# A change to a kernel

A Trainium2 kernel in Tile for eight cores. Each change is traced through the code before it is run; then its result is given, and at the end why.

## The inputs

From the reference program:

~~~python
D_MODEL = 1024
BATCH = 1
SEQ = 512
DEPTH = 1
N_MEM = 256
D_MIX = D_MODEL
D_HGRN = D_MIX // 2
D_POOL = D_MIX - D_HGRN
HGRN_HEADS = 4
HGRN_HEAD_DIM = D_HGRN // HGRN_HEADS
CHUNK = 64
POOL_WINDOWS = (2, 4, 8, 16)
POOL_GROUPS = len(POOL_WINDOWS)
POOL_GROUP_DIM = D_POOL // POOL_GROUPS
D_IN_PROJ = 4 * D_HGRN + D_POOL
D_FF = ((8 * D_MODEL // 3 + 255) // 256) * 256
XA_HEADS = 4
XA_HEAD_DIM = D_MODEL // XA_HEADS
ALPHA = (2.0 * DEPTH) ** 0.25
BETA = (8.0 * DEPTH) ** -0.25
LN_EPS = 1e-5
RMS_EPS = 1e-6
kernel_name = "hymba_hgrn2_pool_macaron_deepnorm"
_drawn_inputs = setup_float32
def setup_float32(seed: int = 0) -> dict:
    key = jax.random.key(0)
    ks = jax.random.split(key, 26)
    L = DEPTH
    nrm = lambda k, shape, scale: jax.random.normal(k, shape, jnp.float32) * scale
    return {
        "x": nrm(ks[0], (BATCH, SEQ, D_MODEL), 1.0),
        "mem": nrm(ks[1], (BATCH, N_MEM, D_MODEL), 1.0),
        "w_ffn1_in": nrm(ks[2], (L, D_MODEL, 2 * D_FF), D_MODEL ** -0.5),
        "w_ffn1_out": nrm(ks[3], (L, D_FF, D_MODEL), BETA * D_FF ** -0.5),
        "ln1_g": 1.0 + nrm(ks[4], (L, D_MODEL), 0.02),
        "ln1_b": nrm(ks[5], (L, D_MODEL), 0.02),
        "w_mix_in": nrm(ks[6], (L, D_MODEL, D_IN_PROJ), D_MODEL ** -0.5),
        "hgrn_lb": nrm(ks[7], (L + 1, D_HGRN), 0.5),
        "hgrn_gnorm": 1.0 + nrm(ks[8], (L, HGRN_HEAD_DIM), 0.02),
        "pool_w": nrm(ks[9], (L, POOL_GROUPS, POOL_GROUP_DIM, POOL_GROUP_DIM), POOL_GROUP_DIM ** -0.5),
        "pool_scale": 1.0 + nrm(ks[10], (L, D_POOL), 0.1),
        "w_mix_out": nrm(ks[11], (L, D_MIX, D_MODEL), BETA * D_MIX ** -0.5),
        "ln2_g": 1.0 + nrm(ks[12], (L, D_MODEL), 0.02),
        "ln2_b": nrm(ks[13], (L, D_MODEL), 0.02),
        "xa_wq": nrm(ks[14], (L, D_MODEL, D_MODEL), D_MODEL ** -0.5),
        "xa_wk": nrm(ks[15], (L, D_MODEL, D_MODEL), D_MODEL ** -0.5),
        "xa_wv": nrm(ks[16], (L, D_MODEL, D_MODEL), BETA * D_MODEL ** -0.5),
        "xa_wo": nrm(ks[17], (L, D_MODEL, D_MODEL), BETA * D_MODEL ** -0.5),
        "ln3_g": 1.0 + nrm(ks[18], (L, D_MODEL), 0.02),
        "ln3_b": nrm(ks[19], (L, D_MODEL), 0.02),
        "w_ffn2_in": nrm(ks[20], (L, D_MODEL, 2 * D_FF), D_MODEL ** -0.5),
        "w_ffn2_out": nrm(ks[21], (L, D_FF, D_MODEL), BETA * D_FF ** -0.5),
        "ln4_g": 1.0 + nrm(ks[22], (L, D_MODEL), 0.02),
        "ln4_b": nrm(ks[23], (L, D_MODEL), 0.02),
    }
def setup_float32(seed=0):
    import zlib
    import numpy as np
    out = dict(_drawn_inputs(seed))
    spreads = {}
    factors = {'ln1_g': 2.789,
     'hgrn_lb': 5.199,
     'hgrn_gnorm': 22.901,
     'ln2_g': 2.862,
     'ln2_b': 2.712,
     'ln3_g': 2.884,
     'ln3_b': 2.806,
     'ln4_g': 7.951,
     'ln4_b': 8.21,
     'pool_scale': 3.48}
    for name, (base, spread) in spreads.items():
        noise = np.random.default_rng([zlib.crc32(name.encode()), seed]).standard_normal(out[name].shape)
        drawn = base * np.exp(spread * noise) if base else spread * noise
        out[name] = __import__('jax').numpy.asarray(drawn.astype(out[name].dtype))
    for name, factor in factors.items():
        out[name] = (out[name] * factor).astype(out[name].dtype)
    return out
def setup_inputs():
    return {k: jnp.asarray(v).astype(jnp.bfloat16) for k, v in setup_float32(0).items()}
~~~

## The kernel

This version passes the check below. Parts that the changes do not touch are left out, as marked.

~~~python
import numpy as np
import ml_dtypes
import concourse.bass as bass
from concourse import mybir
F32 = mybir.dt.float32
BF = mybir.dt.bfloat16
ACT = mybir.ActivationFunctionType
ALU = mybir.AluOpType
AX = mybir.AxisListType
G8 = [list(range(8))]
ALPHA = 2.0 ** 0.25
KT = [(0, 128), (128, 128), (256, 96)]
SMALL = [8, 4, 2, 1]
ROWS = 80
def input_shard_spec():
    c = ("core_a", "core_b", "hbm")
    h = ("core_a", "core_b")
    return {
        "w_ffn1_out": (None, c, None),
        "w_ffn2_out": (None, c, None),
        "hgrn_lb": (None, h),
        "pool_scale": (None, h),
        "pool_w": (None, h, None, None),
        "xa_wk": (None, None, h),
        "xa_wv": (None, None, h),
    }
def _level(n, m):
    s = np.arange(n)[:, None]
    t = np.arange(n)[None, :]
    tb = t % (2 * m)
    base = t - tb
    ref = base + m - 1
    fwd = (tb >= m) & (s > ref) & (s <= t)
    bwd = (tb < m) & (s > t) & (s <= ref)
    return (fwd | bwd).astype(np.float32)
def bc(ap, dim, n):
    shape = list(ap.shape)
    shape[dim] = n
    return ap.broadcast_to(shape)
# ... lines 40 to 59 left out
    per = []
# ... lines 61 to 63 left out
        def band(tile, off):
            tt = np.arange(128)[None, :] + 128 * tile
            ss = np.arange(128)[:, None] + 128 * (tile + off)
            b = ((tt - ss >= 0) & (tt - ss < w) & (ss >= 0)) / np.minimum(tt + 1, w)
            if off == 0:
                b = b - (tt == ss)
            return b.astype(np.float32)
# ... lines 71 to 73 left out
    per = np.stack(per).astype(ml_dtypes.bfloat16)
    return const, per
def kernel(tc, ins, outs):
# ... lines 77 to 80 left out
    NCONST = const_np.shape[1]
    ET = mybir.EngineType
# ... lines 83 to 87 left out
    ):
        def bank(shape=(128, 512), dt=F32):
            return ps.tile(list(shape), dt, tag="bank", name="bank")
        def mm(out, l, r, start, stop):
            return nc.tensor.matmul(out, l, r, start=start, stop=stop)
        def hold(later, earlier):
            tc.add_manual_dep(later.ins, earlier.ins.name,
                              mybir.DependencyInfo(mybir.DependencyClass.Sync, mybir.DependencyReason.DATA),
                              reason="keep the queue free for the exchanges")
        wz = sb.tile([128, 512], BF, name="wz")
# ... lines 98 to 101 left out
        scratch = ps1.tile([128, 512], F32, name="scratch")
        def warm(cols):
            while cols > 0:
                n = min(cols, 512)
                mm(scratch[:, 0:n], wz[:, 0:128], wz[:, 0:n], True, True)
                cols -= n
        load = nc.sync.dma_start
        const = sb.tile([128, NCONST], BF, name="const")
        nc.gpsimd.dma_start(out=const[:, 0:128], in_=const_d[:, 0:128])
        xbuf = sb.tile([128, 8, 1024], BF, name="xbuf", tag="xbuf")
        x_sb = [xbuf[:, t, :] for t in range(4)]
        xT = xbuf[:, 4:8, :].rearrange("p a b -> p (a b)").rearrange("p (k t) -> p k t", k=8)
        def load_x(t):
            load(out=x_sb[t], in_=ins["x"][0, 128 * t : 128 * t + 128, :])
        W = {}
        def alloc_w(i):
            W[i] = (sb.tile([128, 8, 352], BF, name=f"wg{i}", tag="wg"), sb.tile([128, 8, 352], BF, name=f"wu{i}", tag="wu"),
                    sb.tile([128, 3, 1024], BF, name=f"wo{i}", tag="wo"))
        alloc_w(1)
        def load_gu(i, k, n):
            wv = ins[f"w_ffn{i}_in"][0].rearrange("(k p) c -> p k c", p=128)
            return [load(out=W[i][q][:, k : k + n, :], in_=wv[:, k : k + n, bass.ds(pid_s * 352 + 2816 * q, 352)])
                    for q in range(2)]
        def load_wo(i):
            wo = ins[f"w_ffn{i}_out"]
            return [load(out=W[i][2][:, 0:2, :], in_=wo[0, 0:256, :].rearrange("(k p) c -> p k c", p=128)),
                    load(out=W[i][2][0:96, 2, :], in_=wo[0, 256:352, :])]
# ... lines 129 to 139 left out
        vec = sb.tile([ROWS, 128], BF, name="vec")
# ... lines 141 to 145 left out
        lbb = sb.tile([128, 2, 128], BF, name="lbb")
        for j in range(2):
            nc.gpsimd.dma_start(out=lbb[:, j, :], in_=bc(ins["hgrn_lb"][j : j + 1, :], 0, 128))
        wmix = sb.tile([128, 8, 8, 128], BF, name="wmix", tag="wmix")
        mv = ins["w_mix_in"][0].rearrange("(k p) c -> p k c", p=128)
        def load_mix(n):
            b = [1, 2, 4, 0, 3][n]
            return load(out=wmix[:, :, n, :], in_=mv[:, :, bass.ds((pid_s // 2) * 128 + b * 512, 128)])
        wk = sb.tile([128, 8, 256], BF, name="wk")
        wv_ = sb.tile([128, 8, 256], BF, name="wv")
        def load_xa(w, n):
            return load(out=w[:], in_=ins[n][0].rearrange("(k p) c -> p k c", p=128))
        mem_sb = sb.tile([128, 1024], BF, name="mem_sb")
        per = sb.tile([128, 640], BF, name="per")
        poolw = sb.tile([128, 128], BF, name="poolw")
        wmo = sb.tile([128, 2, 1024], BF, name="wmo")
        def cst(i, n=1):
            return const[:, i * 128 : (i + n) * 128]
        ident, ones, mean_m, hmean_m, prefix, suffix = (cst(i) for i in range(6))
        masks = const[:, 13 * 128 : 13 * 128 + 160]
        blk = const[:, 13 * 128 + 160 : 13 * 128 + 288]
        rows_m = const[:, 13 * 128 + 288 : 13 * 128 + 416]
        eps5 = sb.tile([128, 2], F32, name="eps5")
# ... lines 169 to 171 left out
        def transpose_x(ts):
            for k in (0, 4):
                for t in ts:
                    pt = bank((128, 4, 128), BF)
                    for i in range(4):
                        nc.tensor.transpose(pt[:, i, :], x_sb[t][:, (k + i) * 128 : (k + i + 1) * 128], ident)
                    copy = nc.vector.tensor_copy if t % 2 == 0 else nc.scalar.copy
                    copy(xT[:, k : k + 4, t * 128 : (t + 1) * 128], pt[:])
        cols = sb.tile([128, ROWS], F32, name="cols")
        FW = {(1, 0): 32, (1, 1): 32, (2, 0): 16, (2, 1): 16, (4, 0): 16, (4, 1): 32, (4, 2): 16}
        MB = {key_: 4 for key_ in FW}
        zrecv = {}
        for key_, w in MB.items():
            F = FW[key_]
            dims = [128, 8, F, w] if key_[0] == 4 else [128, 8, w, F]
            zrecv[key_] = [sb.tile(dims, BF, name=f"zr{key_[0]}_{key_[1]}_{j}") for j in range(8 // w)]
        hg1 = sb.tile([128, 2, 8, 256], BF, name="hg1")
        hg3 = [sb.tile([128, 8, 8 * FW[(4, j)]], BF, name=f"hg3_{j}") for j in range(3)]
        kv = sb.tile([128, 8, 512], BF, name="kv")
        og = [sb.tile([4 * FW[(4, j)], 8, 256], BF, name=f"og{j}") for j in range(3)]
        shared = [t[:] for z in zrecv.values() for t in z] + [hg1[:]] + [t[:] for t in hg3] + [kv[:]]
        shared += [t[:] for t in og]
        NS = sum(len(z) for z in zrecv.values()) + 4 + 1 + 3 + 3
        with tc.collective(replica_groups=G8, shared_outs=shared, sems=NS) as cc:
            sem = iter(cc.sems)
            def exchange(dst, src, **kw):
                s = next(sem)
                inc = cc.remote_dma_broadcast_einops(dst, src, remote_sem=s, **kw)
                cc.wait_inc(s, inc, acquire=[dst])
            def scatter(key_, j, cuts):
                w = MB[key_]
                F = FW[key_]
                x_first = key_[0] == 4
                snd = sb.tile([128, 8, w, F], BF, name=f"zs{key_[0]}_{key_[1]}_{j}", tag=f"zs{w}_{F}_{j}")
                r = None
                snd = snd[:]
                if x_first:
                    snd = snd.rearrange("p s w f -> p s (w f)").rearrange("p s (f w) -> p s f w", w=w)
                for src, m0 in cuts:
                    m = src.shape[1]
                    dst = snd[:, :, :, m0 : m0 + m] if x_first else snd[:, :, m0 : m0 + m, :]
                    if x_first:
                        dst = dst.rearrange("p s u m -> p m s u")
                    elif len(src.shape) == 5:
                        dst = dst.rearrange("p s m (a u) -> p m s a u", a=2)
                    else:
                        dst = dst.rearrange("p s m u -> p m s u")
                    if m == 1 and m0 % 2 or key_[0] == 2 and j == 1:
                        r = nc.vector.tensor_copy(dst, src)
                    else:
                        r = nc.scalar.copy(dst, src)
                exchange(zrecv[key_][j][:], snd, rearrange="R p S m f -> S p R m f")
                return r
            def newton(y, v, t):
                I32 = mybir.dt.int32
                nc.vector.tensor_scalar(out=t.bitcast(I32), in0=v.bitcast(I32), scalar1=1, scalar2=None,
                                        op0=ALU.logical_shift_right)
                nc.vector.tensor_scalar(out=y.bitcast(I32), in0=t.bitcast(I32), scalar1=-1.0,
                                        scalar2=float(0x5F3759DF), op0=ALU.mult, op1=ALU.add)
                for _ in range(2):
                    nc.vector.tensor_tensor(t, y, y, ALU.mult)
                    nc.vector.scalar_tensor_tensor(out=t, in0=t, scalar=-0.5, in1=v, op0=ALU.mult, op1=ALU.mult)
                    nc.vector.scalar_tensor_tensor(out=y, in0=t, scalar=1.5, in1=y, op0=ALU.add, op1=ALU.mult)
            def reduce_ln(n, c, resid, scale, ah=None, on_act=True):
                pair = n == 2
                F = 32 if pair else FW[(n, c)]
                zr, w = zrecv[(n, c)], MB[(n, c)]
                zz = sb.tile([128, 8, 2, F], BF, name=f"zz{n}{c}", tag=f"zz{c}")
                for j in range(8 // w):
                    acc = bank((128, w, F))
                    ms = slice(w * j, w * j + w)
                    for hf in range(2 if pair else 1):
                        rs = list(range(hf, 8, 2)) if pair else list(range(8))
                        dst = acc[:, :, 16 * hf : 16 * hf + 16] if pair else acc[:]
                        for i, r in enumerate(rs):
                            mm(dst, ident, zr[j][:, r, :, :], i == 0, i == len(rs) - 1)
                    zo, ai, ri = zz[:, ms, 0, :], acc[:], resid[:, ms]
                    if len(resid.shape) == 4:
                        zo, ai = (t.rearrange("p k (a u) -> p k a u", a=2) for t in (zo, ai))
                    nc.vector.scalar_tensor_tensor(out=zo, in0=ai, scalar=scale, in1=ri, op0=ALU.mult, op1=ALU.add)
                    nc.scalar.square(zz[:, ms, 1, :], zz[:, ms, 0, :])
                    if j < 8 // w - 1:
                        yield
                yield
                st = bank((128, 2, F))
                for k in range(8):
                    mm(st[:].rearrange("p a u -> p (a u)"), mean_m, zz[:, k].rearrange("p a u -> p (a u)"),
                       k == 0, k == 7)
                s4 = sb.tile([128, 4, F], F32, name=f"s4_{n}{c}", tag=f"s4{c}")
                zc = sb.tile([128, 8, F], F32, name=f"zc{n}{c}", tag=f"zc{c}")
                hn = hn2[:, :, 32 * c : 32 * c + 32] if pair else sb.tile([128, 8, F], BF, name=f"hn{n}{c}", tag=f"hn{c}")
                hns[(n, c)] = hn
                g = bc(cols[:, 16 * (n - 1) : 16 * (n - 1) + 8].unsqueeze(2), 2, F)
                b = bc(cols[:, 16 * (n - 1) + 8 : 16 * n].unsqueeze(2), 2, F)
                nc.scalar.square(s4[:, 0, :], st[:, 0, :])
                nc.vector.tensor_tensor(s4[:, 1, :], st[:, 1, :], s4[:, 0, :], ALU.subtract)
                y = s4[:, 2, :]
                last = None
                if on_act:
                    nc.vector.tensor_scalar(out=s4[:, 1, :], in0=s4[:, 1, :], scalar1=0.0, scalar2=None, op0=ALU.max)
                    nc.scalar.activation(y, s4[:, 1, :], ACT.Ln, bias=eps5[:, 0:1])
                    last = nc.scalar.activation(y, y, ACT.Exp, scale=-0.5)
                else:
                    nc.vector.tensor_scalar(out=s4[:, 1, :], in0=s4[:, 1, :], scalar1=0.0, scalar2=1e-5,
                                            op0=ALU.max, op1=ALU.add)
                    newton(y, s4[:, 1, :], s4[:, 3, :])
                if pair:
                    yield
                nc.vector.tensor_tensor(zc[:], zz[:, :, 0, :], bc(st[:, 0, :].unsqueeze(1), 1, 8), ALU.subtract)
                nc.vector.tensor_tensor(zc[:], zc[:], g, ALU.mult)
                yield
                np_ = 2 if n == 1 else 1
                for p in range(np_):
                    kw = 8 // np_
                    sl = slice(kw * p, kw * p + kw)
                    nc.vector.tensor_tensor(zc[:, sl, :], zc[:, sl, :], bc(y.unsqueeze(1), 1, kw), ALU.mult)
                    nc.vector.tensor_tensor(hn[:, sl, :], zc[:, sl, :], b[:, sl, :], ALU.add)
                    if n == 1:
                        dst = hg1[:, c, sl, :].rearrange("p k (j r u) -> p (k j) r u", j=2, u=16)
                        src = hn[:, sl, :].rearrange("p k (j u) -> p (k j) u", j=2)
                        exchange(dst, src, repeat="R p q u -> S p q R u")
                yield
                if n == 1:
                    nc.vector.tensor_scalar(out=ah, in0=hn[:], scalar1=ALPHA, scalar2=None, op0=ALU.mult)
            acts, hns = {}, {}
            hn2 = sb.tile([128, 8, 64], BF, name="hn2")
            def gate(n, c, i, m, g, u):
                a, sg = acts[(n, c)]
                r = nc.scalar.activation(sg[0:m, i, :], g, ACT.Silu)
                nc.vector.tensor_tensor(a[0:m, i, :], sg[0:m, i, :], u, ALU.mult)
                return r
            def alloc_act(n, c):
                N = 8 * FW[(n, c)]
                acts[(n, c)] = (sb.tile([128, 3, N], BF, name=f"act{n}{c}", tag=f"act{c}"),
                                sb.tile([128, 3, N], BF, name=f"sg{n}{c}", tag=f"sg{c}"))
            def gate_up_k(n, c, mov):
                wg, wu, _ = W[min(n, 2)]
                alloc_act(n, c)
                pg = [bank((128, 256)) for _ in KT]
                pu = [bank((128, 256)) for _ in KT]
                for k in range(8):
                    for i, (c0, m) in enumerate(KT):
                        mm(pg[i][0:m, :], wg[:, k, c0 : c0 + m], mov(k), k == 0, k == 7)
                        mm(pu[i][0:m, :], wu[:, k, c0 : c0 + m], mov(k), k == 0, k == 7)
                for i, (c0, m) in enumerate(KT):
                    gate(n, c, i, m, pg[i][0:m, :], pu[i][0:m, :])
            def gate_up_i(n, c, i, mov):
                if i == 0:
                    alloc_act(n, c)
                c0, m = KT[i]
                p = bank((128, 2, 8 * FW[(n, c)]))
                for q, w in enumerate(W[min(n, 2)][0:2]):
                    for k in range(8):
                        r = mov(k)
                        o = p[0:m, q, :]
                        if len(r.shape) == 3:
                            o = o.rearrange("p (r x) -> p r x", r=8)
                        mm(o, w[:, k, c0 : c0 + m], r, k == 0, k == 7)
                return gate(n, c, i, m, p[0:m, 0, :], p[0:m, 1, :])
            def down(n, c, hooks={}):
                wo = W[min(n, 2)][2]
                a = acts[(n, c)][0]
                w = MB[(n, c)]
                r = None
                F = FW[(n, c)]
                for j in range(8 // w):
                    cuts = []
                    mts = range(w * j, w * j + w) if n == 1 else range(j, 8, 2)
                    if F == 16:
                        pos = [bank((128, 1, 128)) for _ in mts]
                        for ks in ((0, 1), (2,)):
                            for q, mt in enumerate(mts):
                                for i in ks:
                                    m = KT[i][1]
                                    mm(pos[q][:, 0, :], wo[0:m, i, mt * 128 : (mt + 1) * 128], a[0:m, i, :], i == 0, i == 2)
                        cuts = [(po[:].rearrange("p m (s x) -> p m s x", s=8), q) for q, po in enumerate(pos)]
                    else:
                        for q, mt in enumerate(mts):
                            if q % 2 == 0:
                                po = bank((128, 2, 256))
                            for i, (c0, m) in enumerate(KT):
                                mm(po[:, q % 2, :], wo[0:m, i, mt * 128 : (mt + 1) * 128], a[0:m, i, :], i == 0, i == 2)
                            if q % 2:
                                o = po[:]
                                o = (o.rearrange("p m (j s u) -> p m s j u", j=2, u=16) if n == 1 else
                                     o.rearrange("p m (s x) -> p m s x", s=8))
                                cuts.append((o, q - 1))
                            if mt in hooks:
                                hooks[mt]()
                    r = scatter((n, c), j, cuts)
                    if F == 16 and j in hooks:
                        hooks[j]()
                return r
            def out_proj(n, c, w, act):
                for j in range(2):
                    po = bank((128, 4, 128))
                    for q in range(4):
                        mt = 4 * j + q
                        for i in range(2):
                            mm(po[:, q, :], w[:, i, mt * 128 : (mt + 1) * 128], act[i], i == 0, i == 1)
                    o = po[:].rearrange("p m (s u) -> p m s u", u=16)
                    r = scatter((n, c), j, [(o, 0)])
                return r
            def xmov(hf):
                return lambda k: xT[:, k, 256 * hf : 256 * hf + 256]
            load(out=mem_sb[:], in_=ins["mem"][0, bass.ds((pid_s % 2) * 128, 128), :])
            load_xa(wk, "xa_wk")
            load_mix(0)
            load_mix(1)
            EX = sb.tile([128, 4, 8, 128], BF, name="E")
            E, QL = EX[:, 0:2], EX[:, 2:4, 0:7]
            KL = sb.tile([128, 2, 8, 128], BF, name="KL")
            nc.vector.memset(QL[:, :, 0:3, :], 0.0)
            nc.vector.memset(KL[:, :, 0:3, :], 0.0)
            warm(2560)
            transpose_x((0, 1))
            gate_up_k(1, 0, xmov(0))
            transpose_x((2, 3))
            gate_up_i(1, 1, 0, xmov(1))
            hold1 = down(1, 0)
            hold(load_mix(2), hold1)
            load_xa(wv_, "xa_wv")
# ... lines 394 to 397 left out
            memT = sb.tile([128, 8, 128], BF, name="memT")
# ... lines 399 to 404 left out
            h0 = sb.tile([128, 8, 2, 32], BF, name="h0")
# ... lines 406 to 412 left out
            nc.tensor.transpose(pv[:, 0:68], vec[0:68, :], ident[0:68, 0:68])
            nc.vector.tensor_copy(cols[:, 0:68], pv[:, 0:68])
            ah1 = sb.tile([128, 8, 2, 2, 16], BF, name="ah1")
            ah2 = sb.tile([128, 8, 64], BF, name="ah2")
            lbt = sb.tile([128, 3, 128], F32, name="lbt")
            lb2 = bc(lbt[:, 1, :].unsqueeze(1), 1, 2)
            olb2 = bc(lbt[:, 2, :].unsqueeze(1), 1, 2)
            nc.vector.tensor_tensor(lbt[:, 0, :], lbb[:, 1, :], lbb[:, 0, :], ALU.subtract)
            nc.vector.tensor_scalar(out=lbt[:, 0, :], in0=lbt[:, 0, :], scalar1=40.0, scalar2=None, op0=ALU.min)
            def own(k, t0=0, nt=256):
                return hg1[:, bass.ds(th, 1), k, t0 : t0 + nt].rearrange("p h t -> p (h t)")
            def prev(k, t0=0, nt=256):
                return hg1[:, 0, k, t0 : t0 + nt]
            e = sb.tile([128, 4, 128], F32, name="e", tag="e")
            l2 = sb.tile([128, 4, 128], F32, name="l2", tag="l2")
            la = sb.tile([128, 4, 128], F32, name="la", tag="la")
            kk = sb.tile([128, 4, 128], F32, name="kk", tag="kk")
            lf = sb.tile([128, 4, 128], BF, name="lf")
            key = sb.tile([128, 4, 128], BF, name="key")
            iv = sb.tile([128, 4, 256], BF, name="iv")
            def forget_mm(p):
                src = own if p else prev
                pf = bank((128, 2, 128))
                for t in range(2):
                    for k in range(8):
                        mm(pf[:, t, :], src(k, 128 * t, 128), wmix[:, k, 0, :], k == 0, k == 7)
                return pf
            def forget_log(p, pf):
                sl = slice(2 * p, 2 * p + 2)
                first = nc.scalar.activation(e[:, sl, :], pf[:], ACT.Exp, scale=-1.0)
                nc.vector.tensor_scalar(out=e[:, sl, :], in0=e[:, sl, :], scalar1=1e18, scalar2=None, op0=ALU.min)
                nc.scalar.activation(l2[:, sl, :], e[:, sl, :], ACT.Ln, bias=1.0)
                nc.vector.tensor_tensor(la[:, sl, :], e[:, sl, :], lb2, ALU.mult)
                nc.scalar.activation(la[:, sl, :], la[:, sl, :], ACT.Ln, bias=1.0)
                nc.vector.tensor_tensor(kk[:, sl, :], e[:, sl, :], olb2, ALU.mult)
                nc.vector.tensor_tensor(lf[:, sl, :], la[:, sl, :], l2[:, sl, :], ALU.subtract)
                return first
            def forget_key(p):
                sl = slice(2 * p, 2 * p + 2)
                nc.scalar.activation(l2[:, sl, :], l2[:, sl, :], ACT.Exp, scale=-1.0)
                nc.vector.tensor_tensor(key[:, sl, :], kk[:, sl, :], l2[:, sl, :], ALU.mult)
            def values_mm(p):
                src = own if p else prev
                piv = bank((128, 2, 256))
                for t in range(2):
                    for k in range(8):
                        mm(piv[:, t, :], src(k, 128 * t, 128), wmix[:, k, 1:3, :].rearrange("p n c -> p (n c)"),
                           k == 0, k == 7)
                return piv
            S0 = sb.tile([128, 128], BF, name="S0")
            gate_up_i(1, 1, 2, xmov(1))
            ln0 = reduce_ln(1, 0, h0[:, :, 0, :], 0.5, ah1[:, :, 0].rearrange("p k j u -> p k (j u)"), False)
            next(ln0, None)
            next(ln0, None)
            nc.scalar.preload_act_table_set("natural_log_exp_and_others")
            down(1, 1, {1: lambda: next(ln0)})
            nc.scalar.activation(lbt[:, 0, :], lbt[:, 0, :], ACT.Exp)
            nc.scalar.activation(lbt[:, 1, :], lbt[:, 0, :], ACT.Ln, bias=1.0)
            nc.scalar.activation(lbt[:, 1, :], lbt[:, 1, :], ACT.Exp, scale=-1.0)
            next(ln0, None)
            kvs = sb.tile([128, 512], BF, name="kvs")
            pk = bank((128, 2, 128))
# ... lines 475 to 479 left out
            ln1 = reduce_ln(1, 1, h0[:, :, 1, :], 0.5, ah1[:, :, 1].rearrange("p k j u -> p k (j u)"))
            next(ln1)
            next(ln1)
            pvv = bank((128, 256))
            for k in range(8):
                mm(pvv[:], memT[:, k, :], wv_[:, k, :], k == 0, k == 7)
            next(ln1)
            next(ln1)
            next(ln0, None)
            pf = forget_mm(0)
            forget_log(0, pf)
# ... lines 491 to 493 left out
            exchange(kv[:], kvs[:], repeat="R p f -> S p R f")
            next(ln1, None)
            flag = sb.tile([128, 1], F32, name="flag")
            nc.vector.tensor_copy(flag[:], per[:, 512:513])
            warm(600)
            pf = forget_mm(1)
            gate2 = forget_log(1, pf)
            hold(load(out=wmo[:, 0, :], in_=ins["w_mix_out"][0, bass.ds((pid_s // 2) * 128, 128), :]), gate2)
            load(out=wmo[:, 1, :], in_=ins["w_mix_out"][0, bass.ds((pid_s // 2) * 128 + 512, 128), :])
            wq = sb.tile([128, 8, 1024], BF, name="wq", tag="xbuf")
            for k in range(0, 8, 2):
                load(out=wq[:, k : k + 2, :], in_=ins["xa_wq"][0, 128 * k : 128 * k + 256, :].rearrange("(k p) c -> p k c", p=128))
            qg = sb.tile([128, 2, 256], F32, name="qg")
            sqg = sb.tile([128, 2, 256], BF, name="sqg")
            pqg = [bank((128, 256)) for _ in range(2)]
            def qg_mm(n):
                for k in range(8):
                    mm(pqg[n][:], wmix[:, k, 3 + n, :], own(k), k == 0, k == 7)
                nc.scalar.activation(qg[:, n], pqg[n][:], ACT.Exp, scale=-1.0)
            def cap(n):
                nc.vector.tensor_scalar(out=qg[:, n], in0=qg[:, n], scalar1=1e18, scalar2=None, op0=ALU.min)
            def sig(n):
                nc.scalar.activation(qg[:, n], qg[:, n], ACT.Ln, bias=1.0)
                nc.scalar.activation(qg[:, n], qg[:, n], ACT.Exp, scale=-1.0)
            def gated(n):
                nc.vector.tensor_tensor(sqg[:, n], pqg[n][:], qg[:, n], ALU.mult)
            qs = sqg[:, 0, :]
            def exponents(j):
                pa, pb = bank((128, 4, 128)), bank((128, 4, 128))
                mm(pa[:].rearrange("p a b -> p (a b)"), lf[:, 2 + j, :], cst(6, 4), True, True)
                mm(pb[:, 0:3, :].rearrange("p a b -> p (a b)"), lf[:, 2 + j, :], cst(10, 3), True, True)
                mm(pb[:, 3, :], lf[:, 2 + j, :], suffix if j == 0 else prefix, True, True)
                nc.scalar.activation(E[:, j, 0:4, :], pa[:], ACT.Exp)
                nc.scalar.activation(E[:, j, 4:8, :], pb[:], ACT.Exp)
            def own_values(t):
                piv = bank((128, 256))
                for k in range(8):
                    mm(piv[:], own(k, 128 * t, 128), wmix[:, k, 1:3, :].rearrange("p n c -> p (n c)"), k == 0, k == 7)
                nc.scalar.copy(iv[:, 2 + t, :], piv[:])
# ... lines 533 to 542 left out
            esf = sb.tile([128, 2, 128], BF, name="esf")
            ksf = sb.tile([128, 2, 128], BF, name="ksf")
            nc.scalar.activation(esf[:], psf[:], ACT.Exp)
            nc.vector.tensor_tensor(ksf[:], key[:, 0:2, :], esf[:], ALU.mult)
            exponents(0)
            pkt = bank((128, 2, 128), BF)
            kkm = sb.tile([128, 2, 128], BF, name="kkm")
# ... lines 550 to 558 left out
            Ep = sb.tile([128, 256], BF, name="Ep")
# ... lines 560 to 574 left out
            ST = [sb.tile([128, 128], BF, name=f"ST{j}") for j in range(3)]
            q128 = sb.tile([128, 128], BF, name="q128")
            k128 = sb.tile([128, 128], BF, name="k128")
            qp = sb.tile([128, 256], BF, name="qp")
            osq = sb.tile([128, 256], BF, name="osq")
            o1 = sb.tile([128, 256], F32, name="o1")
            rr = sb.tile([128, 256], F32, name="rr")
            om = sb.tile([128, 256], BF, name="om")
            Sm = sb.tile([128, 2, 5, 32], BF, name="Sm")
            Sd = sb.tile([128, 2, 32], BF, name="Sd")
            Sx = sb.tile([128, 2, 128], BF, name="Sx")
            pl = sb.tile([128, 256], BF, name="pl")
            pm = sb.tile([128, 256], BF, name="pm")
# ... lines 588 to 604 left out
            def mix_out(j):
                js = slice(128 * j, 128 * j + 128)
                po[j] = bank((128, 128))
                mm(po[j][:], S0[:], qp[:, js], True, False)
                if j == 1:
                    mm(po[1][:], iv[:, 2, 0:128], ST[2][:], False, False)
                mm(po[j][:], iv[:, 2 + j, 0:128], ST[j][:], False, True)
                nc.scalar.square(osq[:, js], po[j][:])
            def norm():
                pms = bank((128, 256))
                for j in range(2):
                    js = slice(128 * j, 128 * j + 128)
                    mm(pms[:, js], hmean_m, osq[:, js], True, True)
                nc.scalar.activation(rr[:], pms[:], ACT.Ln, bias=eps5[:, 1:2])
                nc.scalar.activation(rr[:], rr[:], ACT.Exp, scale=-0.5)
            def out_rows():
                for j in range(2):
                    js = slice(128 * j, 128 * j + 128)
                    nc.vector.scalar_tensor_tensor(out=o1[:, js], in0=po[j][:], scalar=cols[:, 66:67], in1=sqg[:, 1, js],
                                                   op0=ALU.mult, op1=ALU.mult)
                for j in range(2):
                    js = slice(128 * j, 128 * j + 128)
                    nc.vector.tensor_tensor(om[:, js], o1[:, js], rr[:, js], ALU.mult)
# ... lines 628 to 650 left out
            for j in range(2):
                nc.vector.tensor_tensor(
                    Sx[:, j].rearrange("p (b t) -> p b t", t=32), bc(Sd[:, j].unsqueeze(1), 1, 4),
                    blk.rearrange("p (b t) -> p b t", t=32), ALU.mult)
            for j in range(2):
# ... lines 656 to 660 left out
            nc.scalar.copy(pl[:], ppl[:].rearrange("p a b -> p (a b)"))
            warm(1000)
            ppm = bank((128, 256))
            mm(ppm[:], poolw[:], pl[:], True, True)
            nc.scalar.activation(pm[:], ppm[:], ACT.Copy, scale=cols[:, 67:68])
            warm(900)
            mix_out(0)
            mix_out(1)
            gated(1)
            warm(300)
            norm()
            out_rows()
            warm(1800)
            for j in range(2):
                js = slice(128 * j, 128 * j + 128)
                hold2 = out_proj(2, j, wmo, [om[:, js], pm[:, js]])
            wxo = sb.tile([128, 8, 1024], BF, name="wxo", tag="wmix")
# ... lines 678 to 686 left out
            for c in (0, 0, 0, 1, 1, 0, 0):
                next(g[c])
            warm(1600)
            next(g[1])
            next(g[1])
            next(g[1])
            warm(300)
            qT = sb.tile([128, 8, 64], BF, name="qT")
            pq = [bank((128, 4, 64)) for _ in range(2)]
            for c in range(2):
                cs = slice(32 * c, 32 * c + 32)
                if c == 1:
                    warm(600)
                for m in range(8):
                    for k in range(8):
                        mm(pq[m // 4][:, m % 4, cs], wq[:, k, m * 128 : (m + 1) * 128], hn2[:, k, cs], k == 0, k == 7)
            nc.vector.tensor_scalar(out=ah2[:], in0=hn2[:], scalar1=ALPHA, scalar2=None, op0=ALU.mult)
            nc.scalar.activation(qT[:, 0:4], pq[0][:], ACT.Copy, scale=1.0 / 16)
            nc.vector.tensor_scalar(out=qT[:, 4:8], in0=pq[1][:], scalar1=1.0 / 16, scalar2=None, op0=ALU.mult)
            warm(700)
            pss = [bank((128, 256)) for _ in range(2)]
            pe = sb.tile([128, 2, 256], F32, name="pe")
            pb_ = sb.tile([128, 2, 256], BF, name="pb_")
            mx = sb.tile([128, 2, 2], F32, name="mx")
            ppt = [bank((128, 2, 128), BF) for _ in range(2)]
            pT = sb.tile([128, 2, 2, 128], BF, name="pT")
            for a in range(2):
                for b in range(2):
# ... lines 715 to 718 left out
            for a in range(2):
                nc.vector.tensor_reduce(mx[:, a, 0:1], pss[a][:], axis=AX.X, op=ALU.max, negate=True)
                nc.scalar.activation(pe[:, a], pss[a][:], ACT.Exp, bias=mx[:, a, 0:1], accum_out=mx[:, a, 1:2])
            for a in range(2):
                nc.vector.reciprocal(mx[:, a, 1:2], mx[:, a, 1:2])
                nc.vector.tensor_scalar(out=pb_[:, a], in0=pe[:, a], scalar1=mx[:, a, 1:2], scalar2=None, op0=ALU.mult)
            for a in range(2):
                warm(1200 if a == 0 else 300)
                for t in range(2):
                    nc.tensor.transpose(ppt[a][:, t, :], pb_[:, a, 128 * t : 128 * t + 128], ident)
                nc.vector.tensor_copy(pT[:, a], ppt[a][:])
            oa = sb.tile([128, 8, 64], BF, name="oa")
            for a in range(2):
                pao = bank((128, 4, 64))
                warm(200)
                for b in range(2):
                    h = 2 * a + b
# ... lines 736 to 739 left out
                nc.scalar.copy(oa[:, 4 * a : 4 * a + 4], pao[:])
            warm(400)
            zz = sb.tile([128, 8, 2, 64], BF, name="zz3")
            for m0, n in ((0, 4), (4, 2), (6, 2)):
                acc = bank((128, n, 64))
                ms = slice(m0, m0 + n)
                for m in range(n):
                    for k in range(8):
                        mm(acc[:, m, :], wxo[:, k, (m0 + m) * 128 : (m0 + m + 1) * 128], oa[:, k, :], k == 0, k == 7)
                nc.vector.tensor_tensor(zz[:, ms, 0, :], acc[:], ah2[:, ms], ALU.add)
                nc.scalar.square(zz[:, ms, 1, :], zz[:, ms, 0, :])
            warm(900)
            st = bank((128, 2, 64))
            for k in range(8):
                mm(st[:].rearrange("p a u -> p (a u)"), mean_m, zz[:, k].rearrange("p a u -> p (a u)"), k == 0, k == 7)
            X0 = [0, 16, 48]
            hn3 = [sb.tile([128, 8, FW[(4, j)]], BF, name=f"hn3{j}") for j in range(3)]
            zce = sb.tile([128, 2, 8, 16], F32, name="zc3e", tag="zc0")
            zc3 = [zce[:, 0], sb.tile([128, 8, 32], F32, name="zc3m", tag="zc1"), zce[:, 1]]
            def ln3_centre(j):
                cs = slice(X0[j], X0[j] + FW[(4, j)])
                nc.vector.tensor_tensor(zc3[j][:], zz[:, :, 0, cs], bc(st[:, 0, cs].unsqueeze(1), 1, 8), ALU.subtract)
            def ln3_gain(j):
                nc.vector.tensor_tensor(zc3[j][:], zc3[j][:], bc(cols[:, 32:40].unsqueeze(2), 2, FW[(4, j)]), ALU.mult)
            def ln3_out(j):
                F = FW[(4, j)]
                cs = slice(X0[j], X0[j] + F)
                nc.vector.tensor_tensor(zc3[j][:], zc3[j][:], bc(s4[:, 2, cs].unsqueeze(1), 1, 8), ALU.mult)
                zi, bi = (t.rearrange("p (a q) x -> p a q x", q=2) for t in (zc3[j][:], bc(cols[:, 40:48].unsqueeze(2), 2, F)))
                nc.vector.tensor_tensor(hn3[j][:].rearrange("p (q a) x -> p a q x", q=2), zi, bi, ALU.add)
                exchange(hg3[j][:], hn3[j][:].rearrange("p k x -> p (k x)"), repeat="R p f -> S p R f")
            s4 = sb.tile([128, 3, 64], F32, name="s43")
            nc.scalar.square(s4[:, 0, :], st[:, 0, :])
            ln3_centre(0)
            nc.vector.tensor_tensor(s4[:, 1, :], st[:, 1, :], s4[:, 0, :], ALU.subtract)
            ln3_gain(0)
            nc.vector.tensor_scalar(out=s4[:, 1, :], in0=s4[:, 1, :], scalar1=0.0, scalar2=None, op0=ALU.max)
            nc.scalar.activation(s4[:, 2, :], s4[:, 1, :], ACT.Ln, bias=eps5[:, 0:1])
            nc.scalar.activation(s4[:, 2, :], s4[:, 2, :], ACT.Exp, scale=-0.5)
            nc.scalar.preload_act_table_set("silu_and_others")
            ln3_centre(1)
            ln3_out(0)
            ln3_gain(1)
            ln3_out(1)
            ln3_centre(2)
            ln3_gain(2)
            ln3_out(2)
            def run(g):
                for _ in g:
                    pass
            def mov2(j):
                v = hg3[j][:].rearrange("p r (k x) -> p r k x", k=8)
                return lambda k: v[:, :, 4 * (k % 2) + k // 2, :]
            rT = sb.tile([128, 4, 128], F32, name="rT", tag="kk")
            rT = [rT[0:64, 2:4, :], rT[:, 0:2, :], sb.tile([64, 2, 128], F32, name="rT2")]
            rT = [t[:].rearrange("p a b -> p (a b)") for t in rT]
            gB, bB = (sb.tile([128, 256], BF, name=n + "B") for n in ("ln4_g", "ln4_b"))
            for n, t in (("ln4_g", gB), ("ln4_b", bB)):
                load(out=t[:], in_=bc(ins[n][0].rearrange("(a c) -> a c", a=4).unsqueeze(0), 0, 32))
            bm = sb.tile([128, 128], F32, name="bm")
            def residual(j):
                F = FW[(4, j)]
                pot = bank((4 * F, 256), BF)
                for q in range(2):
                    nc.tensor.transpose(pot[:, 128 * q : 128 * q + 128],
                                        hx[j][:, q].rearrange("p x a -> p (x a)"), ident)
                nc.vector.tensor_scalar(out=rT[j], in0=pot[:], scalar1=ALPHA, scalar2=None, op0=ALU.mult)
            hx = [sb.tile([128, 2, FW[(4, j)], 4], BF, name=f"hx{j}") for j in range(3)]
            def ln4(j):
                F = FW[(4, j)]
                P = 4 * F
                zt = sb.tile([128, 4, 128], F32, name=f"zt{j}", tag=["e", "l2", "la"][j])
                z, t = (zt[0:P, 2 * i_ : 2 * i_ + 2, :].rearrange("p a b -> p (a b)") for i_ in range(2))
                sm = sb.tile([P, 2, 2], F32, name=f"sm4{j}")
                v = sb.tile([P, 2], F32, name=f"v4{j}")
                orow = sb.tile([P, 256], BF, name=f"orow{j}")
                for q in range(2):
                    cs = slice(128 * q, 128 * q + 128)
                    acc = bank((P, 128))
                    for r in range(8):
                        mm(acc[:], zrecv[(4, j)][q][:, r].rearrange("p x a -> p (x a)"), ident, r == 0, r == 7)
                    nc.vector.scalar_tensor_tensor(out=z[:, cs], in0=acc[:], scalar=0.5, in1=rT[j][:, cs],
                                                   op0=ALU.mult, op1=ALU.add, accum_out=sm[:, q, 0:1])
                    nc.scalar.activation(t[:, cs], z[:, cs], ACT.Square, accum_out=sm[:, q, 1:2])
                    yield
                st = bank((P, 2))
                for q in range(2):
                    mm(st[:], bm[0:P, 0:P], sm[:, q, :], q == 0, q == 1)
                nc.vector.tensor_scalar(out=v[:, 0:1], in0=st[:, 0:1], scalar1=st[:, 0:1], scalar2=st[:, 1:2],
                                        op0=ALU.mult, op1=ALU.subtract)
                nc.vector.tensor_scalar(out=v[:, 0:1], in0=v[:, 0:1], scalar1=0.0, scalar2=-1.0, op0=ALU.min, op1=ALU.mult)
                nc.scalar.activation(v[:, 1:2], v[:, 0:1], ACT.Ln, bias=eps5[0:P, 0:1])
                nc.scalar.activation(v[:, 1:2], v[:, 1:2], ACT.Exp, scale=-0.5)
                yield
                nc.vector.scalar_tensor_tensor(out=t, in0=z, scalar=st[:, 0:1], in1=gB[0:P], op0=ALU.subtract, op1=ALU.mult)
                yield
                nc.vector.scalar_tensor_tensor(out=orow[:], in0=t, scalar=v[:, 1:2], in1=bB[0:P], op0=ALU.mult, op1=ALU.add)
                exchange(og[j][:], orow[:], repeat="R p f -> S p R f")
            def write(j):
                for h, r0 in enumerate([(0,), (256, 128), (384,)][j]):
                    nc.sync.dma_start(
                        out=outs[0][0, r0 : r0 + 128, :].rearrange("(r u) (a c) -> (u a) r c", u=16, a=4),
                        in_=og[j][64 * h : 64 * h + 64])
            for j in range(3):
                nc.vector.tensor_copy(hx[j][:].rearrange("p q x a -> p q a x"), hn3[j][:].rearrange("p (q a) x -> p q a x", q=2))
            warm(7000)
            for i in range(3):
                gate_up_i(4, 0, i, mov2(0))
            nc.vector.tensor_copy(bm[:], rows_m)
            gate_up_i(4, 1, 0, mov2(1))
            down(4, 0)
            gate_up_i(4, 1, 1, mov2(1))
            gate_up_i(4, 1, 2, mov2(1))
            for j in range(3):
                residual(j)
            ln = [ln4(j) for j in range(3)]
            gate_up_i(4, 2, 0, mov2(2))
            next(ln[0])
            next(ln[0])
            down(4, 1)
            gate_up_i(4, 2, 1, mov2(2))
            gate_up_i(4, 2, 2, mov2(2))
            nc.scalar.preload_act_table_set("natural_log_exp_and_others")
            next(ln[0])
            next(ln[0])
            down(4, 2, {0: lambda: run(ln[0])})
            next(ln[1])
            next(ln[1])
            warm(300)
            next(ln[2])
            next(ln[1])
            next(ln[1])
            warm(700)
            next(ln[2])
            run(ln[1])
            write(0)
            warm(300)
            run(ln[2])
            write(1)
            write(2)
~~~

## The check

Each version is built for the chip and then run in the instruction-level simulator with its race detector on. The run must end, and the outputs must be finite and agree with the reference within bounds. A version can fail by a data race, a semaphore race, a deadlock, NaN or inf, wrong values, a read of memory that it has not written, or a refusal by the build. The simulator fills memory that was never written with NaN and refuses most reads of bytes that still belong to an earlier tile. Tile gives a tile its slot at its first write; tiles of one tag take their slots in the order in which the code first writes them, while other ready work may be reordered; a deadlock over slots is found when the kernel is built.

## Change 1, to the kernel above

~~~diff
--- before.py
+++ after.py
@@ -202,7 +202,7 @@
                 w = MB[key_]
                 F = FW[key_]
                 x_first = key_[0] == 4
-                snd = sb.tile([128, 8, w, F], BF, name=f"zs{key_[0]}_{key_[1]}_{j}", tag=f"zs{w}_{F}_{j}")
+                snd = sb.tile([128, 8, w, F], BF, name=f"zs{key_[0]}_{key_[1]}_{j}", tag=f"zs{w}_{F}_{j}" + ("b" if key_ == (2, 1) else ""))
                 r = None
                 snd = snd[:]
                 if x_first:
@@ -216,7 +216,7 @@
                         dst = dst.rearrange("p s m (a u) -> p m s a u", a=2)
                     else:
                         dst = dst.rearrange("p s m u -> p m s u")
-                    if m == 1 and m0 % 2 or key_[0] == 2 and j == 1:
+                    if j == 0 if key_ == (4, 2) else m0 % 2 if m == 1 else m0 == 2 and key_[0] == 2:
                         r = nc.vector.tensor_copy(dst, src)
                     else:
                         r = nc.scalar.copy(dst, src)
@@ -253,32 +253,33 @@
                     if j < 8 // w - 1:
                         yield
                 yield
+                s4 = sb.tile([128, 4, F], F32, name=f"s4_{n}{c}", tag=f"s4{c}")
+                zc = sb.tile([128, 8, F], F32, name=f"zc{n}{c}", tag=f"zc{c}")
+                hn = hn2[:, :, 32 * c : 32 * c + 32] if pair else sb.tile([128, 8, F], BF, name=f"hn{n}{c}", tag=f"hn{c}")
+                g = bc(cols[:, 16 * (n - 1) : 16 * (n - 1) + 8].unsqueeze(2), 2, F)
+                b = bc(cols[:, 16 * (n - 1) + 8 : 16 * n].unsqueeze(2), 2, F)
+                sm = bank((128, F))
                 st = bank((128, 2, F))
+                for k in range(8):
+                    mm(sm[:], mean_m, zz[:, k, 0, :], k == 0, k == 7)
                 for k in range(8):
                     mm(st[:].rearrange("p a u -> p (a u)"), mean_m, zz[:, k].rearrange("p a u -> p (a u)"),
                        k == 0, k == 7)
-                s4 = sb.tile([128, 4, F], F32, name=f"s4_{n}{c}", tag=f"s4{c}")
-                zc = sb.tile([128, 8, F], F32, name=f"zc{n}{c}", tag=f"zc{c}")
-                hn = hn2[:, :, 32 * c : 32 * c + 32] if pair else sb.tile([128, 8, F], BF, name=f"hn{n}{c}", tag=f"hn{c}")
-                hns[(n, c)] = hn
-                g = bc(cols[:, 16 * (n - 1) : 16 * (n - 1) + 8].unsqueeze(2), 2, F)
-                b = bc(cols[:, 16 * (n - 1) + 8 : 16 * n].unsqueeze(2), 2, F)
                 nc.scalar.square(s4[:, 0, :], st[:, 0, :])
+                nc.vector.tensor_tensor(zc[:], zz[:, :, 0, :], bc(sm[:].unsqueeze(1), 1, 8), ALU.subtract)
                 nc.vector.tensor_tensor(s4[:, 1, :], st[:, 1, :], s4[:, 0, :], ALU.subtract)
                 y = s4[:, 2, :]
-                last = None
                 if on_act:
                     nc.vector.tensor_scalar(out=s4[:, 1, :], in0=s4[:, 1, :], scalar1=0.0, scalar2=None, op0=ALU.max)
                     nc.scalar.activation(y, s4[:, 1, :], ACT.Ln, bias=eps5[:, 0:1])
-                    last = nc.scalar.activation(y, y, ACT.Exp, scale=-0.5)
+                    nc.scalar.activation(y, y, ACT.Exp, scale=-0.5)
                 else:
                     nc.vector.tensor_scalar(out=s4[:, 1, :], in0=s4[:, 1, :], scalar1=0.0, scalar2=1e-5,
                                             op0=ALU.max, op1=ALU.add)
                     newton(y, s4[:, 1, :], s4[:, 3, :])
+                nc.vector.tensor_tensor(zc[:], zc[:], g, ALU.mult)
                 if pair:
                     yield
-                nc.vector.tensor_tensor(zc[:], zz[:, :, 0, :], bc(st[:, 0, :].unsqueeze(1), 1, 8), ALU.subtract)
-                nc.vector.tensor_tensor(zc[:], zc[:], g, ALU.mult)
                 yield
                 np_ = 2 if n == 1 else 1
                 for p in range(np_):
@@ -364,13 +365,15 @@
                 return r
             def out_proj(n, c, w, act):
                 for j in range(2):
-                    po = bank((128, 4, 128))
-                    for q in range(4):
-                        mt = 4 * j + q
-                        for i in range(2):
-                            mm(po[:, q, :], w[:, i, mt * 128 : (mt + 1) * 128], act[i], i == 0, i == 1)
-                    o = po[:].rearrange("p m (s u) -> p m s u", u=16)
-                    r = scatter((n, c), j, [(o, 0)])
+                    cuts = []
+                    for m0 in (0, 2):
+                        po = bank((128, 2, 128))
+                        for q in range(2):
+                            mt = 4 * j + m0 + q
+                            for i in range(2):
+                                mm(po[:, q, :], w[:, i, mt * 128 : (mt + 1) * 128], act[i], i == 0, i == 1)
+                        cuts.append((po[:].rearrange("p m (s u) -> p m s u", u=16), m0))
+                    r = scatter((n, c), j, cuts)
                 return r
             def xmov(hf):
                 return lambda k: xT[:, k, 256 * hf : 256 * hf + 256]
@@ -748,7 +751,10 @@
                         mm(acc[:, m, :], wxo[:, k, (m0 + m) * 128 : (m0 + m + 1) * 128], oa[:, k, :], k == 0, k == 7)
                 nc.vector.tensor_tensor(zz[:, ms, 0, :], acc[:], ah2[:, ms], ALU.add)
                 nc.scalar.square(zz[:, ms, 1, :], zz[:, ms, 0, :])
-            warm(900)
+            sm3 = bank((128, 64))
+            for k in range(8):
+                mm(sm3[:], mean_m, zz[:, k, 0, :], k == 0, k == 7)
+            warm(300)
             st = bank((128, 2, 64))
             for k in range(8):
                 mm(st[:].rearrange("p a u -> p (a u)"), mean_m, zz[:, k].rearrange("p a u -> p (a u)"), k == 0, k == 7)
@@ -758,7 +764,7 @@
             zc3 = [zce[:, 0], sb.tile([128, 8, 32], F32, name="zc3m", tag="zc1"), zce[:, 1]]
             def ln3_centre(j):
                 cs = slice(X0[j], X0[j] + FW[(4, j)])
-                nc.vector.tensor_tensor(zc3[j][:], zz[:, :, 0, cs], bc(st[:, 0, cs].unsqueeze(1), 1, 8), ALU.subtract)
+                nc.vector.tensor_tensor(zc3[j][:], zz[:, :, 0, cs], bc(sm3[:, cs].unsqueeze(1), 1, 8), ALU.subtract)
             def ln3_gain(j):
                 nc.vector.tensor_tensor(zc3[j][:], zc3[j][:], bc(cols[:, 32:40].unsqueeze(2), 2, FW[(4, j)]), ALU.mult)
             def ln3_out(j):
@@ -771,15 +777,15 @@
             s4 = sb.tile([128, 3, 64], F32, name="s43")
             nc.scalar.square(s4[:, 0, :], st[:, 0, :])
             ln3_centre(0)
+            ln3_gain(0)
+            ln3_centre(1)
             nc.vector.tensor_tensor(s4[:, 1, :], st[:, 1, :], s4[:, 0, :], ALU.subtract)
-            ln3_gain(0)
             nc.vector.tensor_scalar(out=s4[:, 1, :], in0=s4[:, 1, :], scalar1=0.0, scalar2=None, op0=ALU.max)
             nc.scalar.activation(s4[:, 2, :], s4[:, 1, :], ACT.Ln, bias=eps5[:, 0:1])
             nc.scalar.activation(s4[:, 2, :], s4[:, 2, :], ACT.Exp, scale=-0.5)
             nc.scalar.preload_act_table_set("silu_and_others")
-            ln3_centre(1)
+            ln3_gain(1)
             ln3_out(0)
-            ln3_gain(1)
             ln3_out(1)
             ln3_centre(2)
             ln3_gain(2)
@@ -860,18 +866,18 @@
             gate_up_i(4, 2, 1, mov2(2))
             gate_up_i(4, 2, 2, mov2(2))
             nc.scalar.preload_act_table_set("natural_log_exp_and_others")
+            down(4, 2, {0: lambda: next(ln[0])})
+            next(ln[1])
             next(ln[0])
-            next(ln[0])
-            down(4, 2, {0: lambda: run(ln[0])})
             next(ln[1])
+            run(ln[0])
             next(ln[1])
             warm(300)
             next(ln[2])
             next(ln[1])
-            next(ln[1])
+            run(ln[1])
             warm(700)
             next(ln[2])
-            run(ln[1])
             write(0)
             warm(300)
             run(ln[2])
~~~

### Trace

1. Hunks in order.
- Send tile tag: `snd` of key (2,1) gets tags `zs4_16_0b` and `zs4_16_1b`.
- Copy choice in `scatter`: a new vector/scalar rule.
- `reduce_ln`: a new bank `sm` for the mean, `zc` work moved before the yields, `hns[...]` and `last` removed.
- `out_proj`: two banks of (128, 2, 128) per j in place of one.
- Cross-attention norm: a new bank `sm3`, `warm(900)` becomes `warm(300)`, `ln3_centre` reads `sm3`.
- ln3 order: `ln3_gain(0)`, `ln3_centre(1)` and `ln3_gain(1)` move earlier.
- Tail: the `next`/`run` calls of `ln[0]` and `ln[1]` are reordered around `down(4, 2)`.

2. Space: two new slots are 8·4·16·2 = 1024 B each, +2048 B. Does that still fit? Printed tiles per partition, small ones rounded to 32 B:
- `wz` to `cols`: 1024+4160+16384+17408+256+512+16384+8192+2048+1280+256+4096+32+320 = 72352.
- `zrecv` 20480, `hg1` 8192, `hg3` 8192, `kv` 8192, `og` 12288: 129696.
- Send tiles 4096+2048+2048: 137888.
- `zz`, `s4`, `zc`, `hn`, `hn2` 7168 and act/sg 7680: 152736.
- `EX` to `lbt` 18944, `e` to `kvs` 13568, `flag` 32: 185280.
- `qg` to `pm` 12288: 197568.
- `qT` to `zz3` 8224: 205792.
- `hn3`, `s43`, `rT2`, gB/bB, `bm`, `hx`: 5376, giving 211168.
- `sm4`, `v4` 192 and `orow` 1536: 212896.
The Trainium skill's SBUF page gives about 208 KiB usable, 212992 B. The sum fits with 96 B to spare, taking one slot per tag. The pool's `bufs` and any tile in the missing lines are left out. No refusal follows, but this margin is the thinnest found.

3. Does the copy rule parse as meant? It reads `j == 0` for (4,2); else `m0 % 2` when m is 1; else `m0 == 2 and key_[0] == 2`. (4,2): four cuts of m=1, all vector for j=0, all scalar for j=1. (4,0): alternates. (1,c) and (4,1): m=2, scalar. (2,c): m0=0 scalar, m0=2 vector. Each cut covers its own `m0 : m0 + m`, so j's four columns are all written before `exchange`. Both engines may read PSUM, and the send tile is in SBUF.

4. `out_proj`, j=0: m0=0 gives mt 0,1; m0=2 gives mt 2,3. j=1 gives 4,5 and 6,7. All eight are covered. The source is `p m s u` = 128,2,8,16; the destination `snd[:, :, m0 : m0 + 2, :]` rearranged is the same shape. Does the split make a bank collision? Scalar reads the first bank and vector the second, which are different tiles. PE groups in one bank run one after another, each with start on its first matmul, over disjoint columns, so a cleared bit cannot hurt a finished group. The last returned instruction for (2,1), j=1 is still a vector copy, so `hold2` keeps its engine.

5. Send slots: before, (2,0), (2,1), (4,0), (4,2) took turns in `zs4_16_j`. Now (4,0) follows (2,0) and (4,2) follows (4,0), while (2,1) has its own slot. Only a wait disappears, together with the shared bytes that needed it.

6. `reduce_ln` mean: `mm(sm[:], mean_m, zz[:, k, 0, :], ...)` has output [128, F] fp32 and a moving [128, F] bf16. Are those bytes written? Each `ms` half of `zz[..., 0, :]` is written by `scalar_tensor_tensor` for j=0 and 1 before the yield. The value equals `st[:, 0, :]`. The subtraction has one PSUM input, legal on VectorE. Scalar's square reads `st` and vector reads `sm`: separate banks.

7. Do the generator counts still match? For n=1 yields are after j=0, before statistics, after statistics, after exchange: four, unchanged. `ln0` gets two, then the hook's, then the exchange's, then the end. `ln1` gets two, two, one. For pair there are five; `g[0]` gets three then two, `g[1]` two then three. The fourth step of a pair is now empty because `zc` centring and gain moved before the third yield. `zc` is centred, multiplied by g, then by `y`, then b is added; the order of products is equivalent and all on `nc.vector`.

8. Can an extra bank deadlock? The bank count is left out; `gate_up_k` holds six at once. In `down(1, 1)`'s hook at mt=1 one `po`, `sm` and `st` are live, then a second `po`: four. `sm` and `st` have all their readers before the next yield, so neither stays open across one, whereas `st` formerly did for a pair. Near `ln1`, `pvv` adds one. In the ln3 part `sm3` and `st` are two, and the later accumulators come after their readers. In `out_proj` two are open per j with `sqg` work already past. No cyclic need appears.

9. `hns` removal: no printed line reads `hns[...]`; lines 678 to 686 are left out and cannot be judged. `last` has no reader.

10. ln3: `sm3` is completed before `ln3_centre(0)`. `zce[:, 0]`, `zc3m` and `zce[:, 1]` are separate bytes. Trip j=0: centre, gain, out. j=1: centre, gain after it, out after out(0). j=2: all three in order. `s4[:, 2]` is written by the two activations before `ln3_out(0)`. `warm` writes only `scratch`, so its shorter length changes no value.

11. Tail: `ln[0]` has two steps done; the hook after j=0 of `down(4, 2)` makes statistics, and F is 16 so `hooks[j]()` is called. Next come t, then `run` for `orow` and exchange. `ln[1]`: q0, q1, statistics, t, run. `ln[2]`: q0, q1, run. All finish before their `write`; `write(0)` follows `run(ln[0])`, and `write(1)` follows `run(ln[1])`.

12. Is `ln[0]`'s `st` safe while open longer? It is read by the t step after j=1. Open then: `st`, four `pos`, one `acc`, six at most, the number `gate_up_k` already needs. Reusing j=0's `pos` needs only vector copies placed ahead of the hook. Does the semaphore order shift? `next(sem)` now serves the j=1 scatter before og0; every core runs the same order and each exchange still takes one fresh semaphore. NS is unchanged.

13. Weighing: no changed line yields a wrong value, unordered access or bank cycle. The riskiest new access is vector's read of `sm`/`sm3`, closed by the eight matmuls that fill it from completed `zz`. The remaining doubt is the 96 B margin of step 2 and the unseen uses of `hns`. The forecast is a pass.

Verdict before the run: it passes the check (chance of passing: 81 in 100).

### Result

The version was refused by the build.

~~~text
ValueError: Not enough space for pool "sb" with 207.90625 kb per partition, max_allocated=0 in MemoryType.SB. There was 207.8740234375 kb per partition left
Pool allocated at kernel.py:99
~~~

## Trying a fix

The message says that pool "sb" needs 207.90625 kb per partition, 212896 B, and only 207.8740234375 kb, 212863 B, is left. It is 33 B short. Step 2's sum is that 212896, but its limit of 212992 B is 129 B too high. The change sets this off with the tags `zs4_16_0b` and `zs4_16_1b`, two slots of 8·4·16·2 = 1024 B. A repair has to free at least 33 B and still keep key (2,1) out of the slots of (2,0). The existing slots `zs4_32_0` and `zs4_32_1` have 2048 B each and serve (1,0), (1,1) and then (4,1). In the code `out_proj` for (2,1) comes between `down(1, 1)` and `down(4, 1)`; its send tiles of 1024 B are no larger than these slots, so borrowing them costs no bytes and removes both new slots.

~~~diff
--- before.py
+++ after.py
@@ -203,5 +203,5 @@
                 F = FW[key_]
                 x_first = key_[0] == 4
-                snd = sb.tile([128, 8, w, F], BF, name=f"zs{key_[0]}_{key_[1]}_{j}", tag=f"zs{w}_{F}_{j}" + ("b" if key_ == (2, 1) else ""))
+                snd = sb.tile([128, 8, w, F], BF, name=f"zs{key_[0]}_{key_[1]}_{j}", tag=f"zs{w}_{32 if key_ == (2, 1) else F}_{j}")
                 r = None
                 snd = snd[:]
~~~

The pool total falls by 2048 B to 210848 B, which is 2015 B below what is left. The new waits are (2,1) on the send of (1,1), and (4,1) on the send of (2,1). Both sends come much earlier in the code and depend on nothing later, so no cycle arises. What remains is what the refusal could have hidden: the PSUM bank count is not printed. It looks unlikely to fail. Chance of passing: 88 in 100.

The patched version passed the check.

The run confirms that the pool now fits and that the waits added by the borrowed tags close no cycle; the patched version was not run on a chip. The patch cures the fault for the check. The left-out lines that the forecast feared raised nothing. It gives up part of the change: (2,1) no longer has slots of its own, so it waits for the sends of (1,1), and (4,1) waits for those of (2,1).

## Why change 1 failed

Each new tag in pool "sb" opens a slot of its own, and all the slots of the pool must fit together. That rule comes from how the pool treats tags; the exact limit comes from the message alone. Before the change (2,1) shared `zs4_16_0` and `zs4_16_1` with (2,0), (4,0) and (4,2), and that sharing kept the pool within its space. The added banks are PSUM and cost it nothing.

On a chip. The build refuses this version, so no program exists and nothing reaches a chip.

The trace in hindsight. Step 2 went wrong at its close, not in its addition: the total and the +2048 B are right. It then took "about 208 KiB" as exactly 212992 B, found "96 B to spare" and wrote "No refusal follows". The Trainium skill's SBUF page marks that figure as approximate, and nothing printed showed that all of it was open to the pool.

What the printed code did show was an optional 2048 B spent on a pool left with 0.05 percent of its space, against an approximate limit. That supported a forecast of refusal, or at least near-even odds, rather than 81.

Step 13 kept "the 96 B margin" only as a doubt and named the read of `sm`/`sm3` as the riskiest access. The refused build ran none of the other steps in the simulator. The patched version keeps every other hunk and passed, which bears out their outcome: the added banks, the reordered `next`/`run` calls and the removal of `hns` broke nothing in the check.

To carry over. When a change gives a tile a new tag in a nearly full SBUF pool, add every tag's slot in bytes and treat the skill's "≈208 KiB" as an upper figure: here the pool had 212863 B, 129 B less, so a computed margin of about a hundred bytes does not show a fit.
